# A change to a kernel

A Trainium2 kernel in raw Bass. Each change is traced through the code before it is run; then its result is given, and at the end why.

## The inputs

From the reference program:

~~~python
D_MODEL = 1024
BATCH = 1
SEQ = 256
DEPTH = 1
CHUNK = 64
N_META = 16
META_PAD = CHUNK - N_META
D_MIX = D_MODEL
GLA_HEADS = 4
GLA_VAL = D_MIX // 2
GLA_DV = GLA_VAL // GLA_HEADS
GLA_KEY = GLA_VAL // 2
GLA_DK = GLA_KEY // GLA_HEADS
GLA_GATE_RANK = 16
GLA_TAU = 16.0
SSD_INNER = D_MIX - GLA_VAL
SSD_HEADDIM = 64
SSD_HEADS = SSD_INNER // SSD_HEADDIM
SSD_GROUPS = 2
SSD_HEADS_PER_GROUP = SSD_HEADS // SSD_GROUPS
SSD_STATE = 128
SSD_CONV = 4
SSD_CONV_CH = SSD_INNER + 2 * SSD_GROUPS * SSD_STATE
IN_SPLITS = (GLA_KEY, GLA_KEY, GLA_VAL, GLA_VAL, GLA_GATE_RANK, SSD_INNER, SSD_CONV_CH, SSD_HEADS)
D_IN_PROJ = sum(IN_SPLITS)
N_EXPERTS = 32
TOP_K = 4
D_FF = D_MODEL
SWIGLU_LIMIT = 7.0
SWIGLU_ALPHA = 1.702
MOE_BLOCK = 256
DEEPNORM_ALPHA = (2.0 * DEPTH) ** 0.25
DEEPNORM_BETA = (8.0 * DEPTH) ** -0.25
LN_EPS = 1e-5
RMS_EPS = 1e-6
kernel_name = "hymba_gla_ssd_deepnorm_moe"
~~~

The reference program's inputs, by name, type and shape:

~~~text
x: float32 [1, 256, 1024]
meta_tokens: float32 [16, 1024]
ln_in_g: float32 [1024]
ln_in_b: float32 [1024]
w_in: float32 [1, 1024, 3096]
gla_w_a2: float32 [1, 16, 256]
gla_b_a: float32 [1, 256]
gla_norm_g: float32 [1, 512]
ssd_conv_w: float32 [1, 4, 1024]
ssd_conv_b: float32 [1, 1024]
ssd_dt_bias: float32 [1, 8]
ssd_a_log: float32 [1, 8]
ssd_d: float32 [1, 8]
ssd_norm_g: float32 [1, 512]
w_out: float32 [1, 1024, 1024]
ln1_g: float32 [1, 1024]
ln1_b: float32 [1, 1024]
router_w: float32 [1, 1024, 32]
router_b: float32 [1, 32]
moe_w_gate: float32 [1, 32, 1024, 1024]
moe_w_up: float32 [1, 32, 1024, 1024]
moe_b_gate: float32 [1, 32, 1024]
moe_b_up: float32 [1, 32, 1024]
moe_w_down: float32 [1, 32, 1024, 1024]
moe_b_down: float32 [1, 32, 1024]
ln2_g: float32 [1, 1024]
ln2_b: float32 [1, 1024]
~~~

## The kernel

This version passes the check below. Parts that the changes do not touch are left out, as marked.

~~~python
import concourse.bass as bass
from concourse import mybir
from contextlib import ExitStack
F32 = mybir.dt.float32
BF16 = mybir.dt.bfloat16
I32 = mybir.dt.int32
U32 = mybir.dt.uint32
ALU = mybir.AluOpType
ACT = mybir.ActivationFunctionType
AX_X = mybir.AxisListType.X
P = 128
D = 1024
KT = D // P
SEQ = 256
NT = SEQ // P
META = 16
TOK = META + SEQ
# ... lines 18 to 21 left out
SIN, SHD, SHEADS, SGRP, SST, NCONV = 512, 64, 8, 2, 128, 4
# ... lines 23 to 27 left out
LN_EPS, RMS_EPS = 1e-5, 1e-6
C_Q, C_K, C_V, C_OG, C_A1, C_Z = 0, 256, 512, 1024, 1536, 1552
C_XBC, C_DT = C_Z + SIN, C_Z + SIN + XBC
MH = (slice(0, META), slice(64, 64 + META))
MH1 = 64 + META
SR = 64 + GRANK + SHEADS
# ... lines 34 to 47 left out
U_XBC, U_K, U_V, U_Q, U_Z, U_OG, U_OUT = 0, 4, 5, 7, 8, 10, 12
def build(nc, x, meta, ln_in_g, ln_in_b, w_in, gla_w_a2, gla_b_a, gla_norm_g, ssd_conv_w, ssd_conv_b,
          ssd_dt_bias, ssd_a_log, ssd_d, ssd_norm_g, w_out, ln1_g, ln1_b, router_w, router_b,
          w_gate, w_up, b_gate, b_up, w_down, b_down, ln2_g, ln2_b, out):
    with ExitStack() as ctx:
        def sb(name, shape, dt=F32):
            return ctx.enter_context(nc.sbuf_tensor(name, shape, dt))
        def sem(name):
            return ctx.enter_context(nc.semaphore(name))
        ring = sb("ring", [P, RING, UW])
        arena = sb("arena", [P, 19392 + NT * D + HW])
        bank = [ctx.enter_context(nc.psum_tensor(f"bank{i}", [P, 512], F32)) for i in range(8)]
# ... lines 60 to 72 left out
        xh = cut(0, NT, D)
        metah = cut(2048, D, parts=META)
# ... lines 75 to 77 left out
        hT = cut(3072, KT, TOK)
        mixT = cut(3072, KT, SEQ)
        h1T = cut(3072, KT, SEQ)
# ... lines 81 to 91 left out
        cacc = cut(11648, 2, TOK)
        csig = cut(12192, 2, TOK)
# ... lines 94 to 98 left out
        prow = cut(16576, P, parts=72)
        w_a2e = cut(16704, GKEY, parts=SR)
        w_small = cut(16960, KT, 24)
        Ss = cut(17856, 3, SIN)
        sT = cut(17856, TOK, parts=SR)
        b_dn = arena[96:96 + NE, 13248:13248 + D]
        cg = [cut(at, D) for at in (11648, 10368)]
        rw = cut(12672, KT, NE)
# ... lines 107 to 128 left out
        rwb = cut(19136, KT * NE)
# ... lines 130 to 139 left out
        rank = cut(8160, 3 * NE, parts=1)
        xcount = cut(8256, 1, parts=1, dt=I32)
        xlist2 = cut(8260, 2, MAXX, parts=1, dt=I32)
        xlist = xlist2[:, 0, :]
        flag_e = cut(9344, 3, NE, parts=1)
# ... lines 145 to 151 stand in the diff
            for s in shape:
                n *= s
            v = small[:, o[0]:o[0] + n]
            o[0] += n
            if len(shape) == 2:
                v = v.rearrange("p (a b) -> p a b", a=shape[0])
            return v
# ... lines 159 to 164 stand in the diff
        alog = sm(SHEADS)
        dskip = sm(SHEADS)
        dt_x = sm(3, SHEADS)
        dt_a = sm(3, SHEADS)
        dt_b = sm(3, SHEADS)
        dt_c = sm(3, SHEADS)
        dt_w = sm(3, SHEADS)
        decs = sm(NCH, SHEADS)
        decg = sm(8)
        ssy, sso = sm(4), sm(8)
        rm, rr, rmt = sm(12), sm(12), sm(12)
        rry, rro = rr[:, 0:4], rr[:, 4:12]
        vnew = sm(3)
        gmax = sm(NT)
        gsum = sm(NT)
        eps = sm(1)
        gq = sm(2, 4)
        bq = sm(2, 4)
        ident = sb("ident", [P, P])
        tri = sb("tri", [P, P])
        residual = tri
        ones = sb("ones", [P, P])
# ... lines 187 to 200 stand in the diff
        dsum_ps, dsum_ok, wx_ok, y1_ok = sem("dsum_ps"), sem("dsum_ok"), sem("wx_ok"), sem("y1_ok")
        la_ps, la_sp, la_ok, D_ps, D_ok, kdec = sem("la_ps"), sem("la_sp"), sem("la_ok"), sem("D_ps"), sem("D_ok"), sem("kdec")
        k_ps, v_ps, v_ok, q_ps, q_ok = sem("k_ps"), sem("v_ps"), sem("v_ok"), sem("q_ps"), sem("q_ok")
        us_ps, Ss_ok, ug_ps, Sg_ok, y_ps, o_ps = sem("us_ps"), sem("Ss_ok"), sem("ug_ps"), sem("Sg_ok"), sem("y_ps"), sem("o_ps")
        z_ps, z_sig, z_ok, og_ps, og_sig = sem("z_ps"), sem("z_sig"), sem("z_ok"), sem("og_ps"), sem("og_sig")
        y_mid, ssq, rms_in, rms, mix_y, o_ok, mix_o = sem("y_mid"), sem("ssq"), sem("rms_in"), sem("rms"), sem("mix_y"), sem("o_ok"), sem("mix_o")
        mixT_ps, mixT_act, mixT_dve, wout_ps = sem("mixT_ps"), sem("mixT_act"), sem("mixT_dve"), sem("wout_ps")
        var1, rstd1, rstd_ok, cen, h1p_ok, cg_ok, bdn_ok = (sem("var1"), sem("rstd1"), sem("rstd_ok"), sem("cen"), sem("h1p_ok"), sem("cg_ok"),
                                                            sem("bdn_ok"))
        h1T_ps, h1T_ok, rw_ok, rbb_ps, rbb_ok, logit_ps = sem("h1T_ps"), sem("h1T_ok"), sem("rw_ok"), sem("rbb_ps"), sem("rbb_ok"), sem("logit_ps")
        top_ok, gexp, mask_ok, pos_ps, gate_ok, GT_ps, GT_ok = (sem("top_ok"), sem("gexp"), sem("mask_ok"), sem("pos_ps"), sem("gate_ok"),
                                                                sem("GT_ps"), sem("GT_ok"))
        count_ps, sel0_ok, oh_ok, xT_dve = sem("count_ps"), sem("sel0_ok"), sem("oh_ok"), sem("xT_dve")
        iota_ok, residual_ok, bparts_ok, list_ok = sem("iota_ok"), sem("residual_ok"), sem("bparts_ok"), sem("list_ok")
        sel_ok, selG_ok, gath_ps, xT_ok, selT_ps, selGT_ok = sem("sel_ok"), sem("selG_ok"), sem("gath_ps"), sem("xT_ok"), sem("selT_ps"), sem("selGT_ok")
        g_ps, u_ps, a_ok, sig_ok, u_ok, as_ok, hid_ok = sem("g_ps"), sem("u_ps"), sem("a_ok"), sem("sig_ok"), sem("u_ok"), sem("as_ok"), sem("hid_ok")
        hidT_ps, hidT_ok, d_ps, yd_ok = sem("hidT_ps"), sem("hidT_ok"), sem("d_ps"), sem("yd_ok")
        scat = [sem(f"scat{t}") for t in range(NT)]
        var2, rstd2, fin = sem("var2"), sem("rstd2"), sem("fin")
        def linker(eng, s):
            n = [0]
            def link(ins):
                n[0] += 1
                ins.then_inc(s, 1)
                eng.wait_ge(s, n[0])
# ... lines 226 to 237 left out
        def w_unit(n):
            return ring[:, n // 2, (n % 2) * HW:(n % 2 + 1) * HW].rearrange("p (k n) -> p k n", k=KT)
# ... lines 240 to 243 left out
        def natural(v):
            return v.rearrange("p (q s a k) -> p q a s k", a=2, s=P, k=2)
        def row_group(v, kt):
            return shuffled(v)[:, kt // RPP, kt % RPP // 2, :, kt % 2]
        def ring_at(it, i):
# ... lines 249 to 268 stand in the diff
                    sp.dma_start(w_a2e[0:GRANK, :], gla_w_a2[0]).then_inc(small_in, 16)
                    sp.dma_start(w_a2e[64:64 + GRANK, :], gla_w_a2[0]).then_inc(small_in, 16)
                    sp.dma_start(w_a2e[24:25, :], gla_b_a).then_inc(small_in, 16)
                    sp.dma_start(dtb, ssd_dt_bias.broadcast_to([P, SHEADS])).then_inc(small_in, 16)
                    sp.dma_start(alog, ssd_a_log.broadcast_to([P, SHEADS])).then_inc(small_in, 16)
                    sp.dma_start(dskip, ssd_d.broadcast_to([P, SHEADS])).then_inc(small_in, 16)
            sp.dma_start(lnbc[:, 0, :], ln_in_g.rearrange("(a n) -> a n", a=1).broadcast_to([P, D])).then_inc(lnin_in, 16)
            sp.dma_start(lnbc[:, 1, :], ln_in_b.rearrange("(a n) -> a n", a=1).broadcast_to([P, D])).then_inc(lnin_in, 16)
# ... lines 277 to 283 stand in the diff
                sp.dma_start(unit_dst(spare[h]), half_src(NE - UNROLL, h // 2, h % 2)).then_inc(spare_in, 16)
            load_spare(0)
            def experts(it):
                first = isinstance(it, int) and it == 0
                for i in range(UPE * UNROLL):
# ... lines 289 to 294 left out
                    if first and i == U_OUT // 2:
# ... lines 296 to 338 left out
        def _(pool):
            link = linker(pool, pool_step)
            link(nc.gpsimd.memset(ident[:, :], 0.0))
            nc.gpsimd.affine_select(out=ident[:, :], in_=ident[:, :], compare_op=ALU.not_equal, fill=1.0,
                                    base=0, pattern=[[-1, P]], channel_multiplier=1).then_inc(consts, 1)
            nc.gpsimd.memset(ones[:, :], 1.0).then_inc(consts, 1)
            link(nc.gpsimd.memset(tri[:, :], 1.0 / TAU))
# ... lines 346 to 351 stand in the diff
                    dst, at = cacc[:, c % 2, :], slice(0, TOK)
                else:
                    dst, at = CT[:, c - 6, :], slice(META, TOK)
                nc.gpsimd.tensor_tensor(dst, cacc[:, c % 2, at], csig[:, c % 2, at], ALU.mult).then_inc(silu, 1)
            pool.wait_ge(small_in, 128)
# ... lines 357 to 363 left out
            pool.wait_ge(hT_ps, KT)
            for t in range(NT):
                link(nc.gpsimd.tensor_tensor(xh[:, t, :], xh[:, t, :], lnbc[:, 0, :], ALU.mult))
                ins = nc.gpsimd.tensor_tensor(xh[:, t, :], xh[:, t, :], lnbc[:, 1, :], ALU.add)
# ... lines 368 to 388 left out
            by_row = lambda v: v.unsqueeze(2).broadcast_to([P, KT, NE])
            link(nc.gpsimd.tensor_tensor(rwb[:, :].rearrange("p (k e) -> p k e", k=KT), rw[:, :, :], by_row(pcol[:, 64:72]), ALU.mult))
            nc.gpsimd.tensor_tensor(rw[:, :, :], rw[:, :, :], by_row(pcol[:, 56:64]), ALU.mult)
            for n in (4 * NE, 2 * NE, NE):
                ins = nc.gpsimd.tensor_tensor(rwb[:, 0:n], rwb[:, 0:n], rwb[:, n:2 * n], ALU.add)
                if n > NE:
                    link(ins)
            ins.then_inc(rw_ok, 1)
        @block.scalar
# ... lines 398 to 414 stand in the diff
                b = bank[7] if c % 2 == 0 else bank[3]
                dst, at = (xs, c * P) if c < 4 else (Bt, (c - 4) * P)
                nc.scalar.activation(dst[:, 0:NT, at:at + P], b[:, 0:2 * P].rearrange("p (t n) -> p t n", t=NT), ACT.Copy)
                nc.scalar.activation(dst[0:META, 2, at:at + P], b[0:META, 2 * P:3 * P], ACT.Copy).then_inc(cT_ok, 1)
            for c in range(XC):
# ... lines 420 to 426 left out
            nc.scalar.activation(sT[0:24, :], bank[0][0:24, 0:TOK], ACT.Copy)
            nc.scalar.activation(sT[64:SR, :], bank[0][64:SR, 0:TOK], ACT.Copy).then_inc(sT_ok, 1)
# ... lines 429 to 431 left out
            link(nc.scalar.activation(alog, alog, ACT.Exp))
            link(nc.scalar.activation(flat(dt_a), flat(dt_x), ACT.Abs))
            link(nc.scalar.activation(flat(dt_a), flat(dt_a), ACT.Exp, scale=-1.0))
            nc.scalar.activation(flat(dt_b), flat(dt_a), ACT.Ln, bias=1.0).then_inc(dt_e, 1)
# ... lines 436 to 440 left out
            link(nc.scalar.activation(tmpf, tmpf, ACT.Exp, scale=-1.0))
            for m in MH:
                link(nc.scalar.activation(expD[m, :], expD[m, :], ACT.Exp, scale=-1.0))
            link(nc.scalar.activation(tmpf, tmpf, ACT.Ln, bias=1.0))
            for m in MH:
                ins = nc.scalar.activation(expD[m, :], expD[m, :], ACT.Ln, bias=1.0)
            ins.then_inc(la_sp, 1)
            act.wait_ge(dsum_ps, 1)
            nc.scalar.activation(flat(dt_w[:, 0:NT, :]), bank[6][:, 0:16], ACT.Exp, scale=TAU)
            nc.scalar.activation(dt_w[0:META, 2, :], bank[6][0:META, 16:24], ACT.Exp, scale=TAU)
            nc.scalar.activation(flat(decs), bank[6][:, 32:64], ACT.Exp).then_inc(dsum_ok, 1)
            act.wait_ge(D_ps, 1)
            nc.scalar.activation(tmpf, bank[2][:, :], ACT.Exp)
            for m in MH:
                nc.scalar.activation(expD[m, :], bank[0][m, 0:HK], ACT.Exp)
            nc.scalar.activation(decg, bank[0][:, GKEY:GKEY + 8], ACT.Exp, scale=1.0 / TAU).then_inc(D_ok, 1)
            act.wait_ge(h_ok, NT)
            act.dma_start(lnbc[:, 0, :], ln1_g.broadcast_to([P, D])).then_inc(ln1_in, 16)
            act.dma_start(lnbc[96:96 + NE, 1, :], ln1_b.broadcast_to([NE, D])).then_inc(ln1_in, 16)
            act.dma_start(gq, ln1_g[0].rearrange("(q s k) -> s q k", q=2, k=4)).then_inc(ln1_in, 16)
            act.dma_start(bq, ln1_b[0].rearrange("(q s k) -> s q k", q=2, k=4)).then_inc(ln1_in, 16)
# ... lines 462 to 469 left out
            nc.scalar.activation(qT[:, :, :].rearrange("p a n -> p (a n)"), bank[5][:, :], ACT.Copy, scale=GDK ** -0.5).then_inc(q_ok, 1)
# ... lines 471 to 496 left out
            inv_sqrt(rm, rr, rms_in, 1, rms)
# ... lines 498 to 516 left out
            nc.scalar.preload_act_table_set("natural_log_exp_and_others")
            for t in range(NT):
                act.wait_ge(var1, t + 1)
                link(nc.scalar.activation(rstd[:, t:t + 1], mv[:, t, 1:2], ACT.Ln, bias=eps[:, 0:1]))
                nc.scalar.activation(rstd[:, t:t + 1], rstd[:, t:t + 1], ACT.Exp, scale=-0.5).then_inc(rstd1, 1)
# ... lines 522 to 526 left out
                for q in range(2):
                    ins = nc.scalar.activation(shuffled(h1p[:, t, :])[:, q, :, :, :], natural(xh[:, t, :])[:, q, :, :, :], ACT.Copy,
                                               scale=rstd[:, t:t + 1])
                ins.then_inc(h1p_ok, 1)
            act.wait_ge(top_ok, 1)
            for t in range(NT):
                ins = nc.scalar.activation(exps[:, t, :], logit[:, t, :], ACT.Exp, bias=gmax[:, t:t + 1])
            ins.then_inc(gexp, 1)
            act.wait_ge(ln1_in, 64)
            def xT_evac(g, half, b, dst, done, upto=4):
# ... lines 537 to 539 left out
                for k in range(upto):
                    ins = nc.scalar.activation(dst[:, k, :], b[:, k * P:(k + 1) * P], ACT.Identity, bias=bq[:, half, k:k + 1],
                                               scale=gq[:, half, k:k + 1])
                ins.then_inc(xT_ok, 1)
            def tile(n, par, first, second, ahead, tail):
                act.wait_ge(a_ok, n + 1)
                nc.scalar.activation(s_c, a_c, ACT.Sigmoid, scale=SALPHA).then_inc(sig_ok, 1)
# ... lines 547 to 575 left out
            inv_sqrt(vtmp[:, 0:NT], rstd[:, 0:NT], var2, 1, rstd2)
# ... lines 577 to 579 left out
            act.wait_ge(out_done, 16 * 2 * NT)
        @block.tensor
        def _(pe):
            link = linker(pe, pe_step)
            mm = nc.tensor.matmul
# ... lines 585 to 609 stand in the diff
                if c == 0:
                    pe.wait_ge(pcol_ok, 1)
                if c >= 2:
                    pe.wait_ge(cT_ok, c - 1)
                src = cacc[:, c % 2, :]
                for t in range(NT):
                    tr(b[:, t * P:(t + 1) * P], src[:, META + t * P:META + (t + 1) * P], ident[:, :])
                tr(b[0:META, 2 * P:3 * P], src[:, 0:META], ident[:, :]).then_inc(cT_ps, 1)
            for c in range(XC):
                n = U_XBC + c // 2
                pe.wait_ge(w_landed[n], 16)
# ... lines 621 to 626 stand in the diff
                if c >= 2:
                    c_transposes(c - 2)
            pe.wait_ge(small_in, 128)
            for kt in range(KT):
                r = 64 * (kt % 2)
                ins = mm(bank[0][r:r + 24, 0:TOK], w_small[:, kt, :], hT[:, kt, :], start=kt < 2, stop=kt >= KT - 2)
            ins.then_inc(sT_ps, 1)
            def token_major(outs, n):
                for t in range(NT):
                    for kt in range(KT):
                        ins = mm(outs[t], hT[:, kt, META + t * P:META + (t + 1) * P], wslot(n, kt), start=kt == 0, stop=kt == KT - 1)
                return ins
            def meta_rows(dst, cols, slots):
                for kt in range(KT):
                    for m, (n, a) in zip(MH, slots):
                        ins = mm(dst[m, :], hT[:, kt, 0:META], wslot(n, kt, a, a + cols), start=kt == 0, stop=kt == KT - 1)
                return ins
            pe.wait_ge(w_landed[U_K], 16)
# ... lines 645 to 648 left out
            for dst, a, m in ((bank[1][:, 0:8], META, P), (bank[1][:, 8:16], META + P, P), (bank[1][0:META, 16:24], 0, META)):
                mm(dst, sT[:, a:a + m], ident[0:SR, GRANK:24], start=True, stop=False)
                ins = mm(dst, sT[:, a:a + m], ident[0:SR, 64 + GRANK:SR], start=False, stop=True)
            ins.then_inc(dtT_ps, 1)
            for t in range(NT):
                mm(bank[2][:, t * 256:(t + 1) * 256], sT[:, META + t * P:META + (t + 1) * P], w_a2e[:, :], start=True, stop=True)
            for g, m in enumerate(MH):
                ins = mm(bank[0][m, 0:HK], sT[:, 0:META], w_a2e[:, g * HK:(g + 1) * HK], start=True, stop=True)
            ins.then_inc(la_ps, 1)
            pe.wait_ge(w_landed[U_V], 16)
# ... lines 659 to 662 left out
            for t in range(NT):
                mm(bank[6][:, t * 8:(t + 1) * 8], tri[:, :], dt_c[:, t, :], start=True, stop=True)
            mm(bank[6][0:META, 16:24], tri[0:META, 0:META], dt_c[0:META, 2, :], start=True, stop=True)
            for c in (0, 2, 1, 3):
# ... lines 667 to 669 left out
                ins = mm(bank[6][:, 32 + c * 8:40 + c * 8], ones[r:r + CHUNK, :], dt_c[r:r + CHUNK, c // 2, :], start=True, stop=True)
            ins.then_inc(dsum_ps, 1)
            pe.wait_ge(la_ok, 1)
            for t in range(NT):
                mm(bank[2][:, t * 256:(t + 1) * 256], tri[:, :], la[:, t, :], start=True, stop=True)
            mm(bank[0][MH[0], 0:HK], tri[MH[0], MH[0]], la_m[MH[0], :], start=True, stop=True)
            for c in (0, 2, 1, 3):
                r = CHUNK * (c % 2)
                if c == 1:
                    link(ins)
                    mm(bank[0][MH[1], 0:HK], tri[MH[1], MH[1]], la_m[MH[1], :], start=True, stop=True)
                for i in range(2):
                    ins = mm(bank[0][:, GKEY + i * 4 + c:GKEY + i * 4 + c + 1], la[r:r + CHUNK, c // 2, i * P:(i + 1) * P],
                             ones[r:r + CHUNK, 0:1], start=True, stop=True)
            ins.then_inc(D_ps, 1)
            pe.wait_ge(w_landed[U_V + 1], 16)
            n = U_V + 1
            for dst, at in ((bank[5], META), (bank[7], META + P)):
                for kt in range(KT):
                    ins = mm(dst[:, 256:512], hT[:, kt, at:at + P], wslot(n, kt), start=kt == 0, stop=kt == KT - 1)
# ... lines 690 to 693 left out
            def ssd_update(c):
                b = bank[ssd_banks[c]]
                for g in range(SGRP):
                    if c == 0:
                        k, w = Bt[0:META, 2, g * SST:(g + 1) * SST], xs[0:META, 2, g * 256:(g + 1) * 256]
# ... lines 699 to 701 left out
                    ins = mm(b[:, g * 256:(g + 1) * 256], k, w, start=True, stop=True)
# ... lines 703 to 706 left out
            pe.wait_ge(w_landed[U_Q], 16)
            pe.wait_ge(v_ok, 1)
            for i in range(2):
                for kt in range(KT):
                    ins = mm(bank[5][:, i * SEQ:(i + 1) * SEQ], wslot(U_Q, kt, i * P, (i + 1) * P), hT[:, kt, META:TOK],
                             start=kt == 0, stop=kt == KT - 1)
            ins.then_inc(q_ps, 1)
            pe.wait_ge(v_ok, 3)
            def gla_update(c):
                b, at = (bank[7], 0) if c == 0 else (bank[3] if c % 2 else bank[2], ((c - 1) // 2) * 256)
                for h in range(GH):
# ... lines 718 to 726 left out
                    ins = mm(dst, kk, vv, start=True, stop=True)
# ... lines 728 to 739 left out
            for hf in range(2):
                n = U_Z + hf
                pe.wait_ge(w_landed[n], 16)
                for t in range(NT):
                    for kt in range(KT):
                        ins = mm(bank[(0, 5)[t]][:, hf * 256:(hf + 1) * 256], hT[:, kt, META + t * P:META + (t + 1) * P], wslot(n, kt),
# ... lines 746 to 753 stand in the diff
                b = bank[(4, 1)[(c - 1) // 2]]
                for g in range(SGRP):
                    ins = mm(b[r:r + CHUNK, g * 256:(g + 1) * 256], CT[:, g, (c - 1) * CHUNK:c * CHUNK], Ss[:, c % 3, g * 256:(g + 1) * 256],
                             start=True, stop=True)
                ins.then_inc(y_ps, 1)
            pe.wait_ge(silu, XC)
            pe.wait_ge(Ss_ok, 3)
            def gla_out(hb):
                for c in range(1, NCH + 1):
                    r = CHUNK * ((c - 1) % 2)
                    t = (c - 1) // 2
                    for i in range(2):
                        q = qT[64 * hb:64 * hb + 64, i, (c - 1) * CHUNK:c * CHUNK]
                        ins = mm(bank[3 - hb][r:r + CHUNK, t * 256 + i * GDV:t * 256 + (i + 1) * GDV], q,
# ... lines 768 to 775 left out
            def mix_transposes(b, src, kts):
                for j, kt in enumerate(kts):
                    for t in range(NT):
                        at = (kt % 4) * P
                        ins = tr(b[:, j * SEQ + t * P:j * SEQ + (t + 1) * P], src[:, t, at:at + P], ident[:, :])
                ins.then_inc(mixT_ps, 1)
            for hf in range(2):
                n = U_OG + hf
                pe.wait_ge(w_landed[n], 16)
                for t in range(NT):
                    for kt in range(KT):
                        ins = mm(bank[(6, 7)[t]][:, hf * 256:(hf + 1) * 256], hT[:, kt, META + t * P:META + (t + 1) * P], wslot(n, kt),
# ... lines 788 to 795 stand in the diff
            def out_part(t, kts, nb, first):
                b = bank[((1, 4), (2, 3))[t][nb]]
                for kt in kts:
                    ins = mm(b[:, :], mixT[:, kt, t * P:(t + 1) * P],
                             ring[:, U_OUT // 2 + nb, :].rearrange("p (a k n) -> p a k n", a=2, k=KT)[:, :, kt, :],
# ... lines 801 to 803 left out
            def h1_transposes(t):
                pe.wait_ge(cen, t + 1)
                for half in range(2):
                    b = bank[((0, 5), (6, 7))[t][half]]
                    for j in range(4):
                        kt = half * 4 + j
                        ins = tr(b[:, j * P:(j + 1) * P], xh[:, t, kt * P:(kt + 1) * P], ident[:, :])
                    ins.then_inc(h1T_ps, 1)
            def logits(t, half):
                pe.wait_ge(h1T_ok, 2 * t + half + 1)
                for kt in range(4 * half, 4 * half + 4):
                    ins = mm(bank[(4, 2)[t]][:, 0:NE], h1T[:, kt, t * P:(t + 1) * P], rw[:, kt, :], start=kt == 0, stop=kt == KT - 1)
                if half:
                    ins.then_inc(logit_ps, 1)
# ... lines 818 to 824 stand in the diff
            pe.wait_ge(mix_o, 2)
            mix_transposes(bank[6], og, (0, 1))
            mix_transposes(bank[7], og, (2, 3))
            for nb in range(2):
                out_part(1, (4, 5, 6, 7), nb, True)
# ... lines 830 to 837 left out
            mm(bank[1][:, 0:NE], ones[:, :], rwb[:, 0:NE], start=True, stop=True).then_inc(rbb_ps, 1)
# ... lines 839 to 847 left out
            mm(bank[5][:, 0:NE], tri_b[:, :], maskb[:, 0, :], start=True, stop=True).then_inc(pos_ps, 1)
            mm(bank[3][:, 0:NE], ones_b[:, :], maskb[:, 0, :], start=True, stop=False)
# ... lines 850 to 853 left out
            mm(bank[3][:, 0:NE], tri_b[:, :], maskb[:, 1, :], start=False, stop=True).then_inc(pos_ps, 1)
            def counts():
                for t in range(NT):
                    ins = mm(bank[5][0:1, 0:NE], ones_b[:, 0:1], maskb[:, t, :], start=t == 0, stop=t == 1)
                ins.then_inc(count_ps, 1)
            def gate_transposes():
                pe.wait_ge(gate_ok, 1)
                for t in range(NT):
                    ins = mm(bank[7][96:96 + NE, t * P:(t + 1) * P], gate[:, t, :], ident[:, :], start=True, stop=True)
                ins.then_inc(GT_ps, 1)
            def bias_sums():
                pe.wait_ge(GT_ok, 1)
                pe.wait_ge(bdn_ok, 1)
                for t in range(NT):
                    for h in range(2):
                        mm(bank[2 * t + h][:, :], GT[:, t * P:(t + 1) * P], b_dn[:, h * 512:(h + 1) * 512], start=False, stop=False,
                           skip_group_check=True)
            def gather_part(t, half, banks):
                for k in range(4):
                    ins = mm(banks[k][:, k * P:(k + 1) * P], row_group(h1p[:, t, :], 4 * half + k), sel[:, t, :],
                             start=t == 0 and (k == 0 or banks[k] is not banks[k - 1]), stop=t == 1, skip_group_check=True)
                return ins
            def gather(g, pair, half, b):
                pe.wait_ge(sel_ok, pair + 1)
                for k in range(4):
                    for t in range(NT):
                        ins = mm(b[:, k * P:(k + 1) * P], row_group(h1p[:, t, :], 4 * half + k), sel[:, t, :], start=t == 0, stop=t == 1)
                ins.then_inc(gath_ps, 1)
            def scatter(n, t, par):
                pe.wait_ge(selGT_ok, n + 1)
                pe.wait_ge(yd_ok, n + 1)
                for h in range(2):
                    ins = mm(bank[2 * t + h][:, :], selGT[par][h * SL:(h + 1) * SL, t * P:(t + 1) * P], y_s[h * SL:(h + 1) * SL, :],
                             start=False, stop=False, skip_group_check=True)
                ins.then_inc(scat[t], 1)
            def tile(n, par, first, unit_at, arrived, pp, gathers, scatters):
                def hidden(m, b, free, done):
# ... lines 891 to 894 left out
                    for h in range(2):
                        mm(b[h * SL:(h + 1) * SL, :], oh[:, par, :], bparts[:, m, h * 512:(h + 1) * 512], start=True, stop=False)
                    for q in range(UPM):
                        arrived(UPM * m + q)
                        for k in range(RPP):
# ... lines 900 to 902 left out
                            for h in range(2):
                                ins = mm(b[h * SL:(h + 1) * SL, :], (xA[pp], xB)[q][:, k, par * SL:(par + 1) * SL],
                                         unit_at(UPM * m + q, k)[:, h * 512:(h + 1) * 512], start=False, stop=kt == KT - 1)
# ... lines 906 to 915 left out
                for t in range(NT):
                    ins = tr(bank[6][:, t * P:(t + 1) * P], selG[:, par, t, :], ident[:, :])
# ... lines 918 to 928 left out
                for c in range(4):
                    ins = tr(bank[4][:, c * P:(c + 1) * P], row_group(u_c, c), ident[:, :])
# ... lines 931 to 935 left out
                for q in range(UPM):
                    arrived(2 * UPM + q)
                    for k in range(RPP):
                        kt = RPP * q + k
                        for h in range(2):
                            ins = mm(bank[6][h * SL:(h + 1) * SL, :], hidT[:, kt % 4, (kt // 4) * SL:(kt // 4 + 1) * SL],
                                     unit_at(2 * UPM + q, k)[:, h * 512:(h + 1) * 512], start=kt == 0, stop=kt == KT - 1)
                    ins.then_inc(d_ps if q == UPM - 1 else unit_used, 1)
            def experts(it):
                for k in range(UNROLL):
# ... lines 946 to 948 left out
                    def arrived(u):
                        at = ring_at(it, UPE * k + u)
                        if at is None:
                            pe.wait_ge(spare_in, 16 * 2 * SPARE)
# ... lines 953 to 995 left out
        def _(dve):
            link = linker(dve, dve_step)
            ts = nc.vector.tensor_scalar
            tt = nc.vector.tensor_tensor
# ... lines 1000 to 1040 stand in the diff
                    dve.wait_ge(cT_ps, c - 1)
                acc, b = cacc[:, c % 2, :], bank[4 + c % 3]
                link(ts(acc, b[:, 0:TOK], pcol[:, 16 + c:17 + c], pcol[:, 48 + c:49 + c], ALU.mult, ALU.add))
                for j in range(1, NCONV):
                    ins = stt(acc, b[:, j:j + TOK], pcol[:, 16 + 8 * j + c:17 + 8 * j + c], acc, ALU.mult, ALU.add)
                    if j < NCONV - 1:
# ... lines 1047 to 1050 left out
            tt(dt_x[:, 0:NT, :], bank[1][:, 0:16].rearrange("p (t n) -> p t n", t=NT),
               dtb.unsqueeze(1).broadcast_to([P, NT, SHEADS]), ALU.add)
            tt(dt_x[0:META, 2, :], bank[1][0:META, 16:24], dtb[0:META, :], ALU.add).then_inc(dtx_ok, 1)
            dve.wait_ge(dt_e, 1)
            link(ts(dt_c, dt_a, 1.0, None, ALU.add))
            link(ts(dt_w, dt_c, -1.0, None, ALU.add))
            link(tt(dt_w, dt_a, dt_w, ALU.subtract))
            link(nc.vector.reciprocal(dt_c, dt_c))
            link(tt(dt_w, dt_w, dt_c, ALU.mult))
            link(tt(dt_b, dt_b, dt_w, ALU.add))
            link(stt(dt_x, dt_x, 0.0, dt_b, ALU.max, ALU.add))
            stt(dt_c, dt_x, -1.0, alog.unsqueeze(1).broadcast_to([P, 3, SHEADS]), ALU.mult, ALU.mult).then_inc(dt_ok, 1)
            dve.wait_ge(la_sp, 1)
            stt(la[:, :, :].rearrange("p t n -> p (t n)"), bank[2][:, :], 0.0, tmp[:, :, :].rearrange("p t n -> p (t n)"), ALU.min, ALU.subtract)
            for m in MH:
                ins = stt(la_m[m, :], bank[0][m, 0:HK], 0.0, expD[m, :], ALU.min, ALU.subtract)
# ... lines 1067 to 1069 left out
            link(tt(dt_w[0:META, 2, :], dt_w[0:META, 2, :], dt_x[0:META, 2, :], ALU.mult))
            dve.wait_ge(y1_ok, 1)
            for t, m in ((0, P), (1, P), (2, META)):
# ... lines 1073 to 1082 left out
            def ssd_scan(c):
                dve.wait_ge(us_ps, c + 1)
                if c == 0:
                    copy(Ss[:, 0, :], bank[1][:, :]).then_inc(Ss_ok, 1)
# ... lines 1087 to 1093 left out
                tt(new, new, bank[ssd_banks[c]][:, :], ALU.add).then_inc(Ss_ok, 1)
# ... lines 1095 to 1097 left out
            copy(Sg[:, 0, :, :].rearrange("p a n -> p (a n)"), bank[7][:, 0:2 * GDV]).then_inc(Sg_ok, 1)
            for c in range(1, NCH + 1):
# ... lines 1100 to 1102 left out
                for i in range(2):
                    ins = stt(Sg[:, c, i, :], Sg[:, c - 1, i, :], decg[:, i * 4 + c - 1:i * 4 + c], b[:, at + i * GDV:at + (i + 1) * GDV],
                              ALU.mult, ALU.add)
# ... lines 1106 to 1111 left out
            for t in range(NT):
                dve.wait_ge(y_ps, 2 * t + 2)
                link(tt(y1[:, t, :], y1[:, t, :], bank[(4, 1)[t]][:, :], ALU.add))
# ... lines 1115 to 1117 left out
            link(ts(rm[:, 0:4], ssy, 1.0 / 256, RMS_EPS, ALU.mult, ALU.add))
            ts(rm[:, 4:12], sso, 1.0 / GDV, RMS_EPS, ALU.mult, ALU.add).then_inc(rms_in, 1)
            dve.wait_ge(rms, 1)
            dve.wait_ge(rms_in, 1)
            refine(rr, rm, rmt)
            dve.wait_ge(normg_in, 32)
            for t in range(NT):
                for g in range(SGRP):
                    at = slice(g * 256, (g + 1) * 256)
                    ins = stt(z_t[:, t, at], y1[:, t, at], rry[:, 2 * t + g:2 * t + g + 1], normg[:, GVAL + g * 256:GVAL + (g + 1) * 256],
                              ALU.mult, ALU.mult)
                ins.then_inc(mix_y, 1)
            for t in range(NT):
                for h in range(GH):
                    ins = stt(o_n[:, t, h * GDV:(h + 1) * GDV], bank[3 - h % 2][:, t * 256 + (h // 2) * GDV:t * 256 + (h // 2 + 1) * GDV],
# ... lines 1133 to 1140 left out
            copy(mixT[:, 2:4, :].rearrange("p a n -> p (a n)"), bank[7][:, :]).then_inc(mixT_dve, 1)
            dve.wait_ge(bias_in, 96)
            link(copy(bparts[:, :, :], braw[:, :, :]))
            for n in (2 * NE, NE):
                link(tt(braw[0:n, :, :], braw[0:n, :, :], bparts[0:n, :, :], ALU.subtract))
                ins = copy(bparts[0:n, :, :], braw[0:n, :, :])
# ... lines 1147 to 1151 left out
            stt(b_dn, lnbc[96:96 + NE, 1, :], DN_ALPHA, b_dn, ALU.mult, ALU.add).then_inc(bdn_ok, 1)
            dve.wait_ge(h_ok, NT)
            def add_mix(t, nb):
                dve.wait_ge(wout_ps, 2 * t + nb + 1)
                at = slice(nb * 512, (nb + 1) * 512)
                link(stt(xh[:, t, at], xh[:, t, at], DN_ALPHA, bank[((1, 4), (2, 3))[t][nb]][:, :], ALU.mult, ALU.add))
                return nc.vector.bn_stats(stats[:, nb, :], xh[:, t, at])
            def centre(t):
                nc.vector.bn_aggr(mv[:, t, :], stats[:, :, :]).then_inc(var1, 1)
                dve.wait_ge(var1, t + 1)
                ts(xh[:, t, :], xh[:, t, :], mv[:, t, 0:1], None, ALU.subtract).then_inc(cen, 1)
                link(ts(vtmp[:, t:t + 1], mv[:, t, 1:2], LN_EPS, None, ALU.add))
# ... lines 1164 to 1170 left out
            def scaled(t):
                dve.wait_ge(cen, t + 1)
                stt(cg[t][:, :], xh[:, t, :], rstd[:, t:t + 1], lnbc[:, 0, :], ALU.mult, ALU.mult).then_inc(cg_ok, 1)
# ... lines 1174 to 1194 left out
            tt(rbb[:, :], bank[1][:, 0:NE], rb, ALU.add).then_inc(rbb_ok, 1)
# ... lines 1196 to 1201 left out
            ts(gmax, top8[:, :, 0], -1.0, None, ALU.mult).then_inc(top_ok, 1)
            place(1).then_inc(sel_ok, 1)
            ts(oh[:, 0, :], ones[0:96, 0:SL], eid[0:96, 0:1], None, ALU.mult).then_inc(oh_ok, 1)
# ... lines 1205 to 1230 left out
            def weigh(done, e, par, j=0):
# ... lines 1232 to 1234 left out
                if not isinstance(e, int) or e:
                    ts(oh[:, par, :], ones[0:96, 0:SL], eid[0:96, column(e)], None, ALU.mult).then_inc(oh_ok, 1)
# ... lines 1237 to 1246 left out
            copy(xcount, rank[:, 3 * NE - 1:3 * NE]).then_inc(list_ok, 1)
            def tile(n, par, first, after, pair):
# ... lines 1249 to 1253 left out
                ts(shuffled(a_c)[:, 0, :, :, :], natural(bank[4][:, :])[:, 0, :, :, :], LIMIT, None, ALU.min).then_inc(a_ok, 1)
# ... lines 1255 to 1257 left out
                ts(shuffled(u_c)[:, 0, :, :, :], natural(bank[5][:, :])[:, 0, :, :, :], LIMIT, -LIMIT, ALU.min, ALU.max).then_inc(u_ok, 1)
# ... lines 1259 to 1262 left out
                stt(u_c, u_c, 1.0, a_c, ALU.add, ALU.mult).then_inc(hid_ok, 1)
# ... lines 1264 to 1266 left out
                copy(y_s, bank[6][:, :]).then_inc(yd_ok, 1)
# ... lines 1268 to 1276 left out
            with dve.If(nx > 0):
# ... lines 1278 to 1290 left out
                copy(xlist2[:, :, :], xlf[:, :, :]).then_inc(list_ok, 1)
# ... lines 1292 to 1305 left out
            ts(vtmp[:, 0:NT], mv[:, 0:NT, 1], LN_EPS, None, ALU.add).then_inc(var2, 1)
# ... lines 1307 to 1314 left out
            for t in range(NT):
                for h in range(2):
                    at = slice(h * 512, (h + 1) * 512)
                    stt(z2[:, t, at], z2[:, t, at], rstd[:, t:t + 1], lnbc[:, 1, at], ALU.mult, ALU.add).then_inc(fin, 1)
# ... lines 1319 to 1334 left out
~~~

## The check

Each version is built for the chip and then run in the instruction-level simulator with its race detector on. The run must end, and the outputs must be finite and agree with the reference within bounds. A version can fail by a data race, a semaphore race, a deadlock, NaN or inf, wrong values, a read of memory that it has not written, or a refusal by the build. The simulator fills memory that was never written with NaN and refuses most reads of bytes that still belong to an earlier tile. The race detector takes semaphore waits and drains, with what follows from them, as order. Queue order serves between TensorE's matmuls and transposes, except in the row-tile case below; on another engine it does not order a compute instruction's write after an earlier compute instruction's read, whatever the distance. It also counts as data races, when nothing orders them, two engines on one PSUM bank and 32-partition quadrant, reads included; two matmuls from different row tiles of one tiling mode into one bank and quadrant; and two Pool instructions in which different Q7 cores both read or both write the same 16 partitions, the cores being counted from each operand's start partition. A wait on an engine's compute instruction covers its earlier compute instructions. Most reads of SBUF or PSUM bytes last written under another tensor's name are refused, padding included.

## Change 1, to the kernel above

~~~diff
--- before.py
+++ after.py
@@ -145,7 +145,7 @@
         flag_j = cut(9440, 3, NE, parts=1)
         xlf = cut(9536, 2, MAXX, parts=1)
         xscr = cut(9568, 3 * NE, parts=1)
-        small = sb("small", [P, 352])
+        small = sb("small", [P, 356])
         o = [0]
         def sm(*shape):
             n = 1
@@ -159,6 +159,7 @@
         stats = sm(2, 6)
         mv = sm(3, 2)
         rstd = sm(3)
+        nmr = sm(3)
         vtmp = sm(3)
         pcol = sm(72)
         dtb = sm(SHEADS)
@@ -187,14 +188,14 @@
         x_in = [sem(f"x_in{t}") for t in range(NT)]
         meta_in, params_in, small_in, lnin_in, normg_in = sem("meta_in"), sem("params_in"), sem("small_in"), sem("lnin_in"), sem("normg_in")
         ln1_in, ln2_in, bias_in, late_in, out_done = sem("ln1_in"), sem("ln2_in"), sem("bias_in"), sem("late_in"), sem("out_done")
-        w_landed = [sem(f"w_landed{n}") for n in range(16)]
+        w_landed = [sem(f"w_landed{n}") for n in range(12)]
         landed = [sem(f"landed{s}") for s in range(RING)]
         spare_in = sem("spare_in")
         unit_used = sem("unit_used")
-        half_used = sem("half_used")
         consts, zeroed, pads = sem("consts"), sem("zeroed"), sem("pads")
         pe_step, dve_step, act_step, pool_step, xstep = sem("pe_step"), sem("dve_step"), sem("act_step"), sem("pool_step"), sem("xstep")
-        var_in, rstd_in, xhat = sem("var_in"), sem("rstd_in"), sem("xhat")
+        var_in, rstd_in, nmr_m, nmr_0 = sem("var_in"), sem("rstd_in"), sem("nmr_m"), sem("nmr_0")
+        hat_m, hat_0, hat_1 = sem("hat_m"), sem("hat_0"), sem("hat_1")
         pcol_ps, pcol_ok, hT_ps, hT_act, hT_dve, h_ok = sem("pcol_ps"), sem("pcol_ok"), sem("hT_ps"), sem("hT_act"), sem("hT_dve"), sem("h_ok")
         conv_ps, conv, csig_ok, silu, cT_ps, cT_ok = sem("conv_ps"), sem("conv"), sem("csig_ok"), sem("silu"), sem("cT_ps"), sem("cT_ok")
         sT_ps, sT_ok, dtT_ps, dtx_ok, dt_e, dt_ok = sem("sT_ps"), sem("sT_ok"), sem("dtT_ps"), sem("dtx_ok"), sem("dt_e"), sem("dt_ok")
@@ -249,20 +250,16 @@
             if isinstance(it, int) and it == ROUNDS - 1:
                 return None if i < SPARE else i - SPARE
             return i
+        def hT_bank(kt):
+            return bank[(4, 5, 6, 7, 0, 1, 2, 3)[kt]][:, 3:3 + TOK]
         block = ctx.enter_context(nc.Block())
         @block.sync
         def _(sp):
             for t in range(NT):
                 sp.dma_start(xh[:, t, :], x[0, t * P:(t + 1) * P, :]).then_inc(x_in[t], 16)
-            sp.dma_start(prow[0:8, :], ln_in_g.rearrange("(c p) -> c p", p=P)).then_inc(params_in, 16)
-            sp.dma_start(prow[8:16, :], ln_in_b.rearrange("(c p) -> c p", p=P)).then_inc(params_in, 16)
-            sp.dma_start(prow[16:48, :], ssd_conv_w[0].rearrange("j (c p) -> (j c) p", p=P)).then_inc(params_in, 16)
-            sp.dma_start(prow[48:56, :], ssd_conv_b[0].rearrange("(c p) -> c p", p=P)).then_inc(params_in, 16)
-            sp.dma_start(prow[56:64, :], ln1_g[0].rearrange("(c p) -> c p", p=P)).then_inc(params_in, 16)
-            sp.dma_start(prow[64:72, :], ln1_b[0].rearrange("(c p) -> c p", p=P)).then_inc(params_in, 16)
             for n, c0 in enumerate(W_ORDER):
                 sp.dma_start(w_unit(n), w_in[0, :, c0:c0 + 256].rearrange("(k p) n -> p k n", p=P)).then_inc(w_landed[n], 16)
-                if n == 3:
+                if n == 7:
                     sp.dma_start(w_small[:, :, 0:GRANK], w_in[0, :, C_A1:C_A1 + GRANK].rearrange("(k p) n -> p k n", p=P)).then_inc(small_in, 16)
                     sp.dma_start(w_small[:, :, GRANK:24], w_in[0, :, C_DT:C_DT + SHEADS].rearrange("(k p) n -> p k n", p=P)).then_inc(small_in, 16)
                     sp.wait_ge(zeroed, 1)
@@ -277,7 +274,7 @@
             sp.dma_start(normg[:, 0:GVAL], gla_norm_g.broadcast_to([P, GVAL])).then_inc(normg_in, 16)
             sp.dma_start(normg[:, GVAL:D], ssd_norm_g.broadcast_to([P, SIN])).then_inc(normg_in, 16)
             for n in range(4):
-                sp.dma_start(w_unit(U_OUT + n), w_out[0, :, 256 * n:256 * n + 256].rearrange("(k p) n -> p k n", p=P)).then_inc(w_landed[U_OUT + n], 16)
+                sp.dma_start(w_unit(U_OUT + n), w_out[0, :, 256 * n:256 * n + 256].rearrange("(k p) n -> p k n", p=P)).then_inc(w_landed[n], 16)
             w_used = [((conv_ps, 4),), ((conv_ps, 8),), ((k_ps, 1), (v_ps, 3)), ((q_ps, 1),), ((z_ps, 2),), ((og_ps, 2),),
                       ((wout_ps, 3),), ((wout_ps, 4),)]
             def load_spare(h):
@@ -346,6 +343,15 @@
             link(nc.gpsimd.affine_select(out=tri[:, :], in_=tri[:, :], compare_op=ALU.is_gt, fill=0.0,
                                          base=0, pattern=[[-1, P]], channel_multiplier=1))
             nc.gpsimd.memset(tri[CHUNK:P, 0:CHUNK], 0.0).then_inc(consts, 1)
+            pool.wait_ge(rstd_in, 1)
+            y, v, w = rstd[0:META, 2:3], vtmp[0:META, 2:3], vnew[0:META, 2:3]
+            link(nc.gpsimd.tensor_scalar(v, mv[0:META, 2, 1:2], LN_EPS, None, ALU.add))
+            link(nc.gpsimd.tensor_tensor(w, y, y, ALU.mult))
+            link(nc.gpsimd.tensor_tensor(w, w, v, ALU.mult))
+            link(nc.gpsimd.tensor_scalar(w, w, -0.5, 1.5, ALU.mult, ALU.add))
+            link(nc.gpsimd.tensor_tensor(y, y, w, ALU.mult))
+            link(nc.gpsimd.tensor_tensor(w, mv[0:META, 2, 0:1], y, ALU.mult))
+            nc.gpsimd.tensor_scalar(nmr[0:META, 2:3], w, -1.0, None, ALU.mult).then_inc(nmr_m, 1)
             for c in range(XC):
                 pool.wait_ge(csig_ok, c + 1)
                 if c < 6:
@@ -398,17 +404,34 @@
         def _(act):
             link = linker(act, act_step)
             act.dma_start(metah[:, :], meta).then_inc(meta_in, 16)
+            act.dma_start(prow[0:8, :], ln_in_g.rearrange("(c p) -> c p", p=P)).then_inc(params_in, 16)
+            act.dma_start(prow[8:16, :], ln_in_b.rearrange("(c p) -> c p", p=P)).then_inc(params_in, 16)
+            act.dma_start(prow[16:48, :], ssd_conv_w[0].rearrange("j (c p) -> (j c) p", p=P)).then_inc(params_in, 16)
+            act.dma_start(prow[48:56, :], ssd_conv_b[0].rearrange("(c p) -> c p", p=P)).then_inc(params_in, 16)
+            act.dma_start(prow[56:64, :], ln1_g[0].rearrange("(c p) -> c p", p=P)).then_inc(params_in, 16)
+            act.dma_start(prow[64:72, :], ln1_b[0].rearrange("(c p) -> c p", p=P)).then_inc(params_in, 16)
+            nc.scalar.preload_act_table_set("natural_log_exp_and_others")
             def inv_sqrt(src, dst, wait_for, n, done):
                 act.wait_ge(wait_for, n)
                 link(nc.scalar.activation(dst, src, ACT.Ln))
                 nc.scalar.activation(dst, dst, ACT.Exp, scale=-0.5).then_inc(done, 1)
             def mixT_evac(b, kt):
                 nc.scalar.activation(mixT[:, kt:kt + 2, :].rearrange("p a n -> p (a n)"), b[:, :], ACT.Copy).then_inc(mixT_act, 1)
-            inv_sqrt(vtmp, rstd, var_in, 1, rstd_in)
+            def inv_std(t, n, m):
+                act.wait_ge(var_in, n)
+                link(nc.scalar.activation(rstd[0:m, t:t + 1], mv[0:m, t, 1:2], ACT.Ln, bias=eps[0:m, 0:1]))
+                nc.scalar.activation(rstd[0:m, t:t + 1], rstd[0:m, t:t + 1], ACT.Exp, scale=-0.5).then_inc(rstd_in, 1)
+            inv_std(2, 1, META)
+            act.wait_ge(nmr_m, 1)
+            nc.scalar.activation(metah[:, :], metah[:, :], ACT.Identity, bias=nmr[0:META, 2:3], scale=rstd[0:META, 2:3]).then_inc(hat_m, 1)
+            inv_std(0, 2, P)
+            inv_std(1, 3, P)
+            act.wait_ge(nmr_0, 1)
+            nc.scalar.activation(xh[:, 0, :], xh[:, 0, :], ACT.Identity, bias=nmr[:, 0:1], scale=rstd[:, 0:1]).then_inc(hat_0, 1)
             act.wait_ge(pcol_ok, 1)
             for kt in range(0, KT, 2):
                 act.wait_ge(hT_ps, kt + 1)
-                nc.scalar.activation(hT[:, kt, :], bank[kt % 4][:, 0:TOK], ACT.Identity, bias=pcol[:, 8 + kt:9 + kt],
+                nc.scalar.activation(hT[:, kt, :], hT_bank(kt), ACT.Identity, bias=pcol[:, 8 + kt:9 + kt],
                                      scale=pcol[:, kt:kt + 1]).then_inc(hT_act, 1)
             def c_evac(c):
                 act.wait_ge(cT_ps, c + 1)
@@ -585,25 +608,27 @@
             tr = nc.tensor.transpose
             def keep_clock(b, n):
                 for _ in range(n):
-                    tr(b[:, 0:P], ident[:, :], ident[:, :])
+                    mm(b[:, 0:P], ident[:, :], ident[:, :], start=True, stop=True)
             def wslot(n, kt, a=0, b=256):
                 return w_unit(n)[:, kt, a:b]
             pe.wait_ge(consts, 3)
+            keep_clock(bank[0], 26)
             pe.wait_ge(params_in, 96)
-            tr(bank[7][:, 0:72], prow[:, :], ident[0:72, 0:72]).then_inc(pcol_ps, 1)
-            keep_clock(bank[0], 40)
-            pe.wait_ge(xhat, 3)
+            tr(bank[3][:, 0:72], prow[:, :], ident[0:72, 0:72]).then_inc(pcol_ps, 1)
+            keep_clock(bank[0], 4)
+            pe.wait_ge(pads, 1)
+            pe.wait_ge(hat_m, 1)
             for kt in range(KT):
-                if kt >= 4:
-                    pe.wait_ge(hT_act if kt % 2 == 0 else hT_dve, kt // 2 - 1)
-                b = bank[kt % 4]
-                tr(b[:, 0:META], metah[:, kt * P:(kt + 1) * P], ident[0:META, 0:META])
-                for t in range(NT):
-                    ins = tr(b[:, META + t * P:META + (t + 1) * P], xh[:, t, kt * P:(kt + 1) * P], ident[:, :])
-                ins.then_inc(hT_ps, 1)
-            pe.wait_ge(hT_act, KT // 2)
-            pe.wait_ge(hT_dve, KT // 2)
-            pe.wait_ge(pads, 1)
+                if kt == 7:
+                    pe.wait_ge(pcol_ok, 1)
+                tr(hT_bank(kt)[:, 0:META], metah[:, kt * P:(kt + 1) * P], ident[0:META, 0:META])
+            keep_clock(bank[1], 0)
+            pe.wait_ge(hat_0, 1)
+            for kt in range(KT):
+                tr(hT_bank(kt)[:, META:META + P], xh[:, 0, kt * P:(kt + 1) * P], ident[:, :])
+            pe.wait_ge(hat_1, 1)
+            for kt in range(KT):
+                tr(hT_bank(kt)[:, META + P:TOK], xh[:, 1, kt * P:(kt + 1) * P], ident[:, :]).then_inc(hT_ps, 1)
             def c_transposes(c):
                 b = bank[7] if c % 2 == 0 else bank[3]
                 pe.wait_ge(silu, c + 1)
@@ -621,6 +646,8 @@
                 if c >= 3:
                     pe.wait_ge(conv, c - 2)
                 for kt in range(KT):
+                    if c == 0:
+                        pe.wait_ge(hT_act if kt % 2 == 0 else hT_dve, kt // 2 + 1)
                     ins = mm(bank[4 + c % 3][:, 3:3 + TOK], wslot(n, kt, (c % 2) * P, (c % 2) * P + P), hT[:, kt, :],
                              start=kt == 0, stop=kt == KT - 1)
                 ins.then_inc(conv_ps, 1)
@@ -746,8 +773,6 @@
                                  start=kt == 0, stop=kt == KT - 1)
                     if hf:
                         ins.then_inc(z_ps, 1)
-                if not hf:
-                    ins.then_inc(half_used, 1)
             def ssd_out(c):
                 pe.wait_ge(Ss_ok, c + 1)
                 r = CHUNK * ((c - 1) % 2)
@@ -788,8 +813,6 @@
                                  start=kt == 0, stop=kt == KT - 1)
                     if hf:
                         ins.then_inc(og_ps, 1)
-                if not hf:
-                    ins.then_inc(half_used, 1)
             pe.wait_ge(mix_y, 2)
             mix_transposes(bank[0], z_t, (4, 5))
             mix_transposes(bank[5], z_t, (6, 7))
@@ -818,7 +841,7 @@
             def residual_part(t, h):
                 mm(bank[2 * t + h][:, :], residual[:, :], cg[t][:, h * 512:(h + 1) * 512], start=True, stop=False, skip_group_check=True)
             for n in range(4):
-                pe.wait_ge(w_landed[U_OUT + n], 16)
+                pe.wait_ge(w_landed[n], 32)
             pe.wait_ge(mixT_act, 2)
             for nb in range(2):
                 out_part(0, (4, 5, 6, 7), nb, True)
@@ -1000,41 +1023,45 @@
             stt = nc.vector.scalar_tensor_tensor
             copy = nc.vector.tensor_copy
             for b in (4, 5, 6):
-                nc.vector.memset(bank[b][:, 0:NCONV - 1], 0.0).then_inc(pads, 1)
-            link(nc.vector.memset(sT[:, :], 1.0))
+                link(nc.vector.memset(bank[b][:, 0:NCONV - 1], 0.0))
+            nc.vector.memset(sT[:, :], 1.0).then_inc(pads, 1)
             link(nc.vector.memset(mv[:, :, :], 1.0))
             link(nc.vector.memset(dt_x[:, :, :], 0.0))
-            nc.vector.memset(eps, LN_EPS)
+            link(nc.vector.memset(eps, LN_EPS))
             nc.vector.memset(w_a2e[:, :], 0.0).then_inc(zeroed, 1)
+            dve.wait_ge(zeroed, 1)
             def refine(y, v, t):
                 link(tt(t, y, y, ALU.mult))
                 link(tt(t, t, v, ALU.mult))
                 link(ts(t, t, -0.5, 1.5, ALU.mult, ALU.add))
                 link(tt(y, y, t, ALU.mult))
+            counted = [0]
             def moments(src, n, t):
                 for i in range(2):
                     last = nc.vector.bn_stats(stats[0:n, i, :], src[:, i * 512:(i + 1) * 512])
                 link(last)
-                link(nc.vector.bn_aggr(mv[0:n, t, :], stats[0:n, :, :]))
+                counted[0] += 1
+                nc.vector.bn_aggr(mv[0:n, t, :], stats[0:n, :, :]).then_inc(var_in, 1)
+                dve.wait_ge(var_in, counted[0])
+            dve.wait_ge(meta_in, 16)
+            moments(metah[:, :], META, 2)
             for t in range(NT):
                 dve.wait_ge(x_in[t], 16)
                 moments(xh[:, t, :], P, t)
-            dve.wait_ge(meta_in, 16)
-            moments(metah[:, :], META, 2)
-            ts(vtmp, mv[:, :, 1], LN_EPS, None, ALU.add).then_inc(var_in, 1)
             dve.wait_ge(pcol_ps, 1)
-            copy(pcol, bank[7][:, 0:72]).then_inc(pcol_ok, 1)
-            dve.wait_ge(rstd_in, 1)
-            dve.wait_ge(var_in, 1)
-            refine(rstd, vtmp, vnew)
-            for t in range(NT):
-                ts(xh[:, t, :], xh[:, t, :], mv[:, t, 0:1], rstd[:, t:t + 1], ALU.subtract, ALU.mult).then_inc(xhat, 1)
-            ts(metah[:, :], metah[:, :], mv[0:META, 2, 0:1], rstd[0:META, 2:3], ALU.subtract, ALU.mult).then_inc(xhat, 1)
+            copy(pcol, bank[3][:, 0:72]).then_inc(pcol_ok, 1)
+            for t in range(NT):
+                link(ts(vtmp[:, t:t + 1], mv[:, t, 1:2], LN_EPS, None, ALU.add))
+                dve.wait_ge(rstd_in, t + 2)
+                refine(rstd[:, t:t + 1], vtmp[:, t:t + 1], vnew[:, t:t + 1])
+                if t == 0:
+                    stt(nmr[:, 0:1], mv[:, 0, 0:1], -1.0, rstd[:, 0:1], ALU.mult, ALU.mult).then_inc(nmr_0, 1)
+            ts(xh[:, 1, :], xh[:, 1, :], mv[:, 1, 0:1], rstd[:, 1:2], ALU.subtract, ALU.mult).then_inc(hat_1, 1)
             dve.wait_ge(pcol_ok, 1)
             for kt in range(1, KT, 2):
                 dve.wait_ge(hT_ps, kt + 1)
-                ts(hT[:, kt, :], bank[kt % 4][:, 0:TOK], pcol[:, kt:kt + 1], pcol[:, 8 + kt:9 + kt], ALU.mult, ALU.add).then_inc(hT_dve, 1)
-            dve.wait_ge(pads, 3)
+                ts(hT[:, kt, :], hT_bank(kt), pcol[:, kt:kt + 1], pcol[:, 8 + kt:9 + kt], ALU.mult, ALU.add).then_inc(hT_dve, 1)
+            dve.wait_ge(pads, 1)
             for c in range(XC):
                 dve.wait_ge(conv_ps, c + 1)
                 if c >= 2:
~~~

### Trace

1. Hunks in diff order.
- `small` grows from 352 to 356 columns and gains `nmr = sm(3)`.
- `w_landed` goes from 16 semaphores to 12. `half_used` and `xhat` go, and `nmr_m, nmr_0, hat_m, hat_0, hat_1` come.
- `hT_bank(kt)` maps kt 0..7 to banks 4,5,6,7,0,1,2,3, columns 3:275. The `prow` DMAs leave SP, and the small DMAs move from n == 3 to n == 7.
- The w_out DMAs now increment `w_landed[n]`, n = 0..3.
- Pool gains seven [16,1] ops. ACT gains the `prow` DMAs, a table preload, `inv_std` and two normalisations.
- PE: `keep_clock` uses matmul, hT transposes are split in three passes, conv c = 0 waits per kt, the `half_used` increments go, and the w_out wait is 32.
- DVE: one `pads` increment, `var_in` counted per moment, per-tile refine, `nmr_0`, `hat_1`.

2. Does `small` hold everything? stats 12, mv 6, rstd 3, nmr 3, vtmp 3 and pcol 72 make 99. dtb, alog and dskip bring 123, five dt tensors of 24 bring 243, and decs 32 and decg 8 bring 283. ssy, sso and three of 12 bring 331. vnew 3, gmax 2, gsum 2, eps 1, gq 8 and bq 8 bring 355, which fits 356.

3. `w_landed` as SP issues it. The W_ORDER loop issues `w_unit(n)` with `.then_inc(w_landed[n], 16)`; PE reads indices up to U_OG + 1 = 11, so 12 semaphores match. At n == 7 SP meets `sp.wait_ge(zeroed, 1)`, which depends only on DVE memsets. Then come the small, lnbc and normg DMAs, followed by w_out for n = 0..3 with `.then_inc(w_landed[n], 16)`. All these lines are printed, and none waits on PE or on w_landed.

4. The waits on those semaphores. For c = 0, n = 0 + 0 // 2 = 0 and PE runs `pe.wait_ge(w_landed[n], 16)`. c = 2 waits on index 1, c = 4 on 2, and c = 7 on 3. Can w_out's increments reach `w_landed[0]` before PE passes the 16? PE comes to it only after all hT transposes, which need x loads, moments and the normalisation, and SP never stops for it. The two DMAs on index 0 can therefore both be in flight. The Trainium skill's DMA page says a DMA's 16 counts come from engines finishing independently, that completion is not FIFO per issuing engine, and that two DMAs in flight on one semaphore can fill each other's count. So >= 16 can be met by, say, 15 counts from w_in unit 0 and one from w_out unit 0, and `hT` would multiply a partly landed unit. Being on one SP queue does not close this.

5. Does anything else order them? The later wait `pe.wait_ge(w_landed[n], 32)` needs both DMAs complete and is sound alone. It comes after the earlier waits and adds no order between the second increment and the >= 16 wait. The destinations are different ring units (0..3 against 12..15), so no slot-reuse wait exists either. The fault stands for indices 0 to 3.

6. The meta chain. DVE waits `meta_in`, runs `moments`, and var_in = 1. ACT computes rstd[0:16,2] using `eps`, whose memset is now linked, and rstd_in = 1. Pool passes and refines with links, since `v`, `w`, `y` sit in columns 2 of vtmp, vnew and rstd, on one Q7 core. nmr_m = 1 follows and ACT rewrites `metah`. DVE's read of metah is behind var_in 1, so no hazard is left.

7. The x tiles. rstd_in reaches 2 for t = 0 and 3 for t = 1; DVE waits t + 2, matching. All three increments are ACT's own, in order. `nmr[:, 0:1]` is written by `stt` after refine's last link, and ACT's hat_0 activation waits `nmr_0`. xh[:,1] is written by DVE after its own linked refine. The next `bn_stats` cannot overwrite `stats` early: `dve.wait_ge(var_in, counted[0])` runs for 1, 2 and 3.

8. PSUM in the transposes. `pcol` now comes from bank 3; PE rewrites bank 3 at kt = 7 after `pcol_ok`. DVE copies it after three moments, needing only pcol_ps, so no cycle forms. `pads` = 1 rides on the sT memset after linked memsets of banks 4, 5 and 6, so the columns 0:3 are settled before PE enters those banks. In the last pass ACT reads bank 4 while PE writes bank 5 or later, never the same bank.

9. Conv against evacuation. c = 0 writes bank 4 at kt = 0 after hT_act >= 1, which is the evacuation of bank 4. kt = 1 waits hT_dve >= 1, and kt = 7 waits hT_dve >= 4. When c = 1 enters bank 5 all eight evacuations are over. Operands keep their shapes. `keep_clock(bank[1], 0)` emits nothing.

10. Removed names: whether left-out lines use `xhat` or `half_used` cannot be seen. The printed `w_used` list uses neither.

11. Weighing. Normalisation, banks and space trace clean. The remaining fault is the reuse of `w_landed[0..3]` by unordered w_out DMAs while PE's >= 16 waits are pending. It is a property of the program rather than of one timing, and a detector of waits that different increments can meet should report it at the first conv wait. Values may well be right in a given run. The doubt is whether the detector takes DMAs of one queue as ordered. The forecast is a semaphore race.

Verdict before the run: it fails with a semaphore race (chance of passing: 20 in 100).

### Result

The version failed with a semaphore race.

~~~text
SemaphoreRace: PE (I-989) waits for semaphore $112 w_landed0 >= 16, which can be met by SP (I-54) (incremented it to 16) and also by SP (I-79) (incremented it to 32): on hardware the wait may pass after either.
~~~

## Trying a fix

Steps 3 to 5 found this: SP's I-54 is the w_in load of unit 0 and I-79 the first w_out load, both on `w_landed0`, under PE's I-989 wait for 16. The same reuse sits on indices 1 to 3. One further semaphore for all four w_out loads separates them and spends fewer than restoring four.

~~~diff
--- before.py
+++ after.py
@@ -189,5 +189,5 @@
         meta_in, params_in, small_in, lnin_in, normg_in = sem("meta_in"), sem("params_in"), sem("small_in"), sem("lnin_in"), sem("normg_in")
         ln1_in, ln2_in, bias_in, late_in, out_done = sem("ln1_in"), sem("ln2_in"), sem("bias_in"), sem("late_in"), sem("out_done")
-        w_landed = [sem(f"w_landed{n}") for n in range(12)]
+        w_landed = [sem(f"w_landed{n}") for n in range(U_OUT + 1)]
         landed = [sem(f"landed{s}") for s in range(RING)]
         spare_in = sem("spare_in")
@@ -275,5 +275,5 @@
             sp.dma_start(normg[:, GVAL:D], ssd_norm_g.broadcast_to([P, SIN])).then_inc(normg_in, 16)
             for n in range(4):
-                sp.dma_start(w_unit(U_OUT + n), w_out[0, :, 256 * n:256 * n + 256].rearrange("(k p) n -> p k n", p=P)).then_inc(w_landed[n], 16)
+                sp.dma_start(w_unit(U_OUT + n), w_out[0, :, 256 * n:256 * n + 256].rearrange("(k p) n -> p k n", p=P)).then_inc(w_landed[U_OUT], 16)
             w_used = [((conv_ps, 4),), ((conv_ps, 8),), ((k_ps, 1), (v_ps, 3)), ((q_ps, 1),), ((z_ps, 2),), ((og_ps, 2),),
                       ((wout_ps, 3),), ((wout_ps, 4),)]
@@ -841,6 +841,5 @@
             def residual_part(t, h):
                 mm(bank[2 * t + h][:, :], residual[:, :], cg[t][:, h * 512:(h + 1) * 512], start=True, stop=False, skip_group_check=True)
-            for n in range(4):
-                pe.wait_ge(w_landed[n], 32)
+            pe.wait_ge(w_landed[U_OUT], 64)
             pe.wait_ge(mixT_act, 2)
             for nb in range(2):
~~~

Indices 0 to 11 then receive one load each, so 16 can only mean that unit. Index 12 receives four times 16, and PE waits for the full 64, which no subset of the four loads can supply. The semaphore total equals that of the kernel before the change: five names come, and two names and three entries go. The remaining risk is a fault in the normalisation or transposes that this message hid, though the trace and a recount find none. Chance of passing: 84 in 100.

The patched version passed the check.

The run confirms that w_out's own entry clears the race and that no second fault shows under the check; nothing was run on a chip. The patch cures the fault and gives up one saved semaphore entry of the change. That `w_landed[U_OUT]` serves only w_out rests on the length of `W_ORDER`, which is left out; the failing version built with 12 entries, which bounds it. The hunks were not tested singly.

## Why change 1 failed

For a wait for at least a count, an increment that it did not count is safe when it is ordered after the wait, or after the increments that the wait counted. A w_out increment on indices 0 to 3 had neither order. The message names the wait and both loads on index 0; the printed lines do the same on indices 1 to 3. Before the change w_out had its own `w_landed[U_OUT + n]`, indices 12 to 15.

On a chip PE could read a partly landed unit: the Trainium skill's DMA page says two DMAs in flight on one semaphore can fill each other's count, with stale data seen in a test program. For this kernel that is not run.

The trace in hindsight. The forecast was right. Step 4 decided it, and step 5 rightly denied that the later >= 32 wait helps. The sum of 355 columns in step 2 recounts correctly, with decs at 32 taken from the read of `bank[6][:, 32:64]`. The result settles step 11's doubt: the checker does not take two DMAs of one SP queue as completing in order. Step 10 left the omitted lines open; the patched version, which also lacks `xhat` and `half_used`, shows that their removal does no harm under the check.

To carry over. When a DMA's completion is moved onto a semaphore that another DMA already uses, check that the new increment is ordered after every lower-threshold wait, or after the increments which that wait counts. One issuing queue and a later wait for the full sum do not supply that order.
